# A change to a kernel

A Trainium2 kernel in raw Bass. Each change is traced through the code before it is run; then its result is given, and at the end why.

## The inputs

From the reference program:

~~~python
D_MODEL = 2048
BATCH = 1
SEQ = 256
DEPTH = 1
POOL_WINDOWS = (2, 4, 8, 16)
POOL_GROUPS = 4
POOL_WIDTH = D_MODEL // 2
POOL_GROUP_DIM = POOL_WIDTH // POOL_GROUPS
GLA_HEADS = 4
GLA_KEY_DIM = D_MODEL // 2
GLA_VALUE_DIM = D_MODEL
GLA_HEAD_K = GLA_KEY_DIM // GLA_HEADS
GLA_HEAD_V = GLA_VALUE_DIM // GLA_HEADS
GLA_GATE_RANK = 16
GLA_GATE_TAU = 16.0
GLA_CHUNK = 64
D_FF = -(-8 * D_MODEL // (3 * 256)) * 256
N_BRANCHES = 2
EPS = 1e-6
IN_SIZES = (POOL_WIDTH, GLA_KEY_DIM, GLA_KEY_DIM, GLA_VALUE_DIM, GLA_GATE_RANK, GLA_VALUE_DIM, N_BRANCHES * D_MODEL)
D_IN = sum(IN_SIZES)
DEPTH_2 = 2
MEM_TOKENS = 256
ROPE_THETA = 10000.0
Q_BLOCK = 128
MLA_HEADS = D_MODEL // 256
QK_NOPE_DIM = 128
QK_ROPE_DIM = 64
QK_HEAD_DIM = QK_NOPE_DIM + QK_ROPE_DIM
V_HEAD_DIM = 128
Q_LORA_RANK = D_MODEL // 4
KV_LORA_RANK = D_MODEL // 8
MLA_WIDTH = MLA_HEADS * V_HEAD_DIM
CONV_WIDTH = D_MODEL // 4
CONV_K = 3
MEM_HEADS = 4
MEM_HEAD_DIM = D_MODEL // 16
def setup_inputs(seed=0):
    out = dict(first_inputs(seed))
    for name, value in second_inputs(seed + 1).items():
        if name != "x":
            out[name + "_2"] = value
    return out
def setup_inputs(seed=0):
    import zlib
    import numpy as np
    out = dict(_drawn_inputs(seed))
    spreads = {}
    factors = {'b_branch_gates': 8.0,
     'q_norm_g_2': 8.0,
     'kv_norm_g_2': 8.0,
     'mem_norm_g_2': 8.0,
     'post_norm_g_2': 3.627}
    for name, (base, spread) in spreads.items():
        noise = np.random.default_rng([zlib.crc32(name.encode()), seed]).standard_normal(out[name].shape)
        drawn = base * np.exp(spread * noise) if base else spread * noise
        out[name] = __import__('jax').numpy.asarray(drawn.astype(out[name].dtype))
    for name, factor in factors.items():
        out[name] = (out[name] * factor).astype(out[name].dtype)
    return out
~~~

## The kernel

This version passes the check below. Parts that the changes do not touch are left out, as marked.

~~~python
from contextlib import ExitStack
import numpy as np
import concourse.bass as bass
from concourse import mybir
F32 = mybir.dt.float32
F32R = mybir.dt.float32r
I32 = mybir.dt.int32
ACT = mybir.ActivationFunctionType
ALU = mybir.AluOpType
AX = mybir.AxisListType
T = 256
DM = 2048
# ... lines 13 to 67 left out
def weight_groups(a):
# ... lines 69 to 109 left out
    for l in range(2):
# ... lines 111 to 113 left out
        def uq(j):
            add(f"uq{l}{j}", "qlT", w_q, 384 * j, 384, range(4), ev=("a", 2))
        def ukv(j):
# ... lines 117 to 140 left out
class Plan:
# ... lines 142 to 144 left out
        self.first, self.end, self.evac, self.slabs, self.slab_at = {}, {}, {}, [], []
        self.split, self.loaded = [], []
# ... lines 147 to 164 left out
        self.steps = n
        J = len(self.slabs)
        self.slot = [j % NSPLIT if j < J - NLAST // 2 else NSPLIT + j - (J - NLAST // 2) for j in range(J)]
    def ahead(self, step):
        if not step:
            return 0
        j = self.slab_at[min(step, self.steps) - 1]
# ... lines 172 to 180 left out
SQ = counted([*((f"h{h}", 2) for h in range(4)), ("wo0", 2), ("wo1", 2), ("wo2", 2), ("wo3", 2),
              ("r0", 8), *((f"d{c}", 2) for c in range(4)), ("r1", 8),
              *((f"{n}0", 2) for n in ("ql", "kv")), *((f"o0{c}", 2) for c in range(4)), ("r2", 8),
              *((f"{n}1", 2) for n in ("ql", "kv")), *((f"o1{c}", 2) for c in range(4))])
RS = counted([("x", 1), *((f"h{h}{i}", 1) for h in range(4) for i in range(2)), ("mem", 1), ("wo", 1), ("r0", 1),
              ("ffn", 1), ("r1", 1), ("ql0", 1), ("kv0", 1), ("lay0", 1), ("r2", 1), ("ql1", 1), ("kv1", 1),
              ("lay10", 1), ("lay11", 1)])
SC = {"wo": 2, "ffn": 4, "lay0": 6, "lay1": 8}
RP = counted([("tab", 21), *(x for l in range(2) for x in ((f"kv{l}", 7), *((f"uq{l}{j}", 6) for j in range(4))))])
BETWEEN = ("mv1", "mk1")
ADDS, TURNS = (4, 6, 8, 11), 9
MEM_FROM, MEM_LOADS, MEM_SPLITS = ("d30", "o00"), ((-16, -15, 6, 10), (4, 5, 14, 20)), ((1, 5, 12, 16), (8, 12, 20, 26))
# ... lines 193 to 202 stand in the diff
    def __init__(self, engine):
        self.engine, self.seen = engine, {}
    def wait_ge(self, sem, value):
        if self.seen.get(id(sem), 0) < value:
            self.seen[id(sem)] = value
            self.engine.wait_ge(sem, value)
class Memory:
    pass
def buffers(nc, ctx):
    m = Memory()
    base = 1152
    def at(name, shape, off, dt=F32):
        return nc.alloc_sbuf_tensor_at(name, shape, dt, offset=base + int(off * 1024))
    def halves(name, nk, off_h, off_l):
        return at(name + "h", [128, nk, T], off_h, F32R), at(name + "l", [128, nk, T], off_l, F32R)
    RA, RB, RC = 68, 100, 132
    m.pm = [ctx.enter_context(nc.psum_tensor(f"pm{i}", [128, 2, 512], F32)) for i in range(2)]
    m.pb = {i: ctx.enter_context(nc.psum_tensor(f"pb{i}", [128, 512], F32)) for i in (4, 5, 6, 7)}
# ... lines 221 to 273 left out
    m.MST = [at("mst0", [128, 2, 512], 188), at("mst1", [128, 2, 512], RC + 44)]
    m.memA = [halves("memA0", 8, RA, RA + 16), halves("memA1", 8, RA + 8, 208)]
    m.memB = [halves("memB0", 8, RC + 44, RC + 60), halves("memB1", 8, RC + 52, RC + 68)]
    m.memS = [[at(f"memS{n}{i}", [128, 4, T], o) for i, o in enumerate((first, 4.5))] for n, first in ((0, 196), (1, 208))]
    m.facc = at("facc", [128, 2, DM], RC + 16)
    m.FST = [at(f"fst{i}", [128, 2, 512], RC + 32 + 4 * i) for i in range(2)]
    m.fT = [halves("fT0", 12, RA, RA + 12), halves("fT1", 12, RC + 40, RC + 52)]
# ... lines 281 to 285 left out
    m.yT = halves("yT", 16, RA, RA + 16)
    m.qlT = halves("qlT", 4, RA + 8, RA + 24)
    m.kvT = halves("kvT", 2, RA + 6, RA + 22)
    m.qT = [halves(f"qT{i}", 2, RC + 16 + 4 * i, RC + 18 + 4 * i) for i in range(2)]
    m.qTr = [halves(f"qTr{i}", 1, RC + 24 + 2 * i, RC + 25 + 2 * i) for i in range(2)]
    m.kT = [halves(f"kT{i}", 2, RC + 28 + 4 * i, RC + 30 + 4 * i) for i in range(2)]
    m.qmT = halves("qmT", 4, RC + 28, RC + 32)
    m.mkS = halves("mkS", 4, RC + 36, RC + 40)
    m.vt = at("vt", [128, 2, 8, 128], RC + 36)
    m.gates = [at(f"gt{i}", [128, 2, 512], RC + 44 + 4 * i) for i in range(4)]
# ... lines 296 to 301 stand in the diff
    m.rtmp = [at(f"rt{i}", [128, 2, 2, 32], 220 + 0.5 * i) for i in range(4)]
    m.cosT = at("cosT", [128, 2, 32], 222)
    m.sinT = at("sinT", [128, 2, 32], 222.25)
    m.invf = at("invf", [128, 32], 222.5)
    m.posi = at("posi", [128, 2], 222.625, I32)
    m.WO2 = at("WO2", [128, 2, DM], RC + 16)
    m.BC3 = at("BC3", [128, DM], RC + 36)
    m.uT = [at(f"uT{l}", [128, 4, T], 200 + 8 * l) for l in range(2)]
    m.cT = [at(f"cT{l}", [128, 4, T], 204 + 8 * l) for l in range(2)]
    m.acts = {"hT": m.hT, "paT": m.paT, "mixT": m.mixT, "memT": m.memT, "x2T": m.x2T, "fT0": m.fT[0], "fT1": m.fT[1],
              "xT3": m.xT3, "qlT": m.qlT, "kvT": m.kvT, "yT": m.yT}
# ... lines 313 to 316 left out
    m.neg_half, m.pf, m.ones, m.first = stat(2), stat(2), stat(1), stat(1)
# ... lines 318 to 345 left out
def piece(k):
    return next(i for i, (_, end) in enumerate(PIECES) if k < end)
def ready(p, act, k, layer):
    if act in ("hT", "x2T", "xT3"):
        n = {"hT": 0, "x2T": 0, "xT3": 16 * (layer + 1)}[act]
        return ("hT_l" if act == "hT" else "xt_l"), n + k + 1
    if act in ("paT", "oT"):
        return act + "_l", k + 1
    if act == "mixT":
        return "mix_l", k // 2 + 1
    if act in ("memT", "memA", "memB"):
        return "mem_l", k // 4 + 1 if act == "memT" else {"memA": 4, "memB": 20}[act] + k + 1
    if act in ("qlT", "kvT"):
        return act[:2] + "_l", (4 if act == "qlT" else 2) * layer + k + 1
# ... lines 360 to 366 stand in the diff
    x_in = a["x"].rearrange("b (h p) d -> p (b h) d", p=128)
    def load(j):
        g, kts, _ = p.slabs[j]
        r = m.raw[j % NRAW][:, 0:len(kts) * g.n].rearrange("p (k n) -> p k n", n=g.n)
        o = 0
        for ap, n in g.cols:
            if j >= NRAW:
                w.wait_ge(s["lo"], p.split[j - NRAW])
            e.dma_start(r[:, :, o:o + n], ap[kts[0] * 128:(kts[-1] + 1) * 128, :].rearrange("(k p) n -> p k n", p=128)
                        ).then_inc(s[f"raw{j % NRAW}"], 16)
            o += n
    def load_x(i):
        k = slice(*PIECES[i])
        e.dma_start(m.xT[:, k, :], a["xT"][:, k, :]).then_inc(s[f"d_t{i}"], 16)
    def spread(dst, src):
        e.dma_start(dst[:, :], src.broadcast_to([128, DM])).then_inc(s["d_bc"], 16)
    def memory_again(n):
        for c in range(4):
# ... lines 385 to 391 stand in the diff
                w.wait_ge(s["f_l"], 22)
            e.dma_start(m.memS[n][c % 2][:, :, :], a["memT"][:, 4 * c:4 * c + 4, :]).then_inc(s[f"d_m{c}"], 16)
    def across(src, sem, at0, waits):
        for a in range(4):
            for r in range(4):
                if r % 2 == 0:
                    yield at0 + 2 * a + r // 2
# ... lines 399 to 402 left out
    def background():
# ... lines 404 to 433 left out
        w.wait_ge(s["mm"], p.end["ya3"])
# ... lines 435 to 441 left out
        for c in range(4):
            yield 483 + 3 * c
            w.wait_ge(s["mm"], p.end["yb3"])
# ... lines 445 to 450 left out
        w.wait_ge(s["mm"], p.end["mv0"])
        spread(m.BC2, a["norm_ffn_post"])
        yield from memory_again(0)
        for l in range(2):
            yield p.first[f"ql{l}"] + ROUNDS[5][2] + 2
            w.wait_ge(s["pv"], 12 * l + 12)
# ... lines 457 to 465 left out
    bg = background()
    due = next(bg)
    step = 0
    for j in range(NRAW, len(p.slabs)):
        while p.ahead(step) < j - NRAW:
            step += 1
        while due < step:
            due = next(bg, p.steps)
        load(j)
    while due < p.steps:
        due = next(bg, p.steps)
# ... lines 477 to 521 left out
def tensor_program(nc, s, m, p):
    e = nc.tensor
    w = Waits(e)
    pb, ident = m.pb, m.ident
    bank = {}
# ... lines 527 to 529 left out
    def turn(b, j, src):
        w.wait_ge(s["d_id"], 16)
        for half in range(2):
            o = j * T + half * 128
            ins = e.transpose(pb[b][:, o:o + 128], src[half], ident[:, :])
        return ins
    def turn_pair(b, src, f0):
        for j in range(2):
            ins = turn(b, j, [src[:, half, (f0 + j) * 128:(f0 + j + 1) * 128] for half in range(2)])
        return ins
    def row_sums(at0, src, sem, value, done, stat):
# ... lines 541 to 544 left out
        for half in range(2):
            ins = e.matmul(pb[5][:, half:half + 1], src[:, half * 128:half * 128 + 128], m.ones, start=True, stop=True)
        ins.then_inc(s[done], 1)
        bank[5] = ("st_v", RS[stat])
    def pool(c):
        for i in range(2):
# ... lines 551 to 555 left out
            for f in range(2):
# ... lines 557 to 559 left out
                ins = e.matmul(pb[4 + i][:, o + 128:o + T], late, win[:, 1, 128:T], start=False, stop=True,
                               skip_group_check=True)
            ins.then_inc(s["pool_m"], 1)
        for i in range(2):
# ... lines 564 to 567 left out
            for f in range(2):
                o, cols = pb[4 + i][:, f * T:(f + 1) * T], slice(f * 128, (f + 1) * 128)
                for h in range(2):
# ... lines 571 to 573 left out
                    ins = e.matmul(o, wh[:, cols], dl, start=False, stop=(h == 1))
# ... lines 575 to 587 left out
    def head(h):
        V, E = m.HV[h], m.E
        at0 = p.end[f"v{h}"]
# ... lines 591 to 594 left out
        for half in range(2):
            for ft in range(2):
                c0, o = h * 256 + ft * 128, half * 256 + ft * 128
                ins = e.matmul(pb[4][:, o:o + 128], m.la[:, half, c0:c0 + 128], m.cM[:, half * 128:half * 128 + 128],
                               start=True, stop=True)
        ins.then_inc(s["sc_m"], 1)
        bank[4] = ("g_c", 2 * h + 1)
        for i in range(2):
# ... lines 603 to 605 left out
            for j in range(4):
                for ft in range(2):
                    ins = e.matmul(pb[4 + i][:, j * 128:j * 128 + 128], E[:, 4 * i + j, 0, ft, :], E[:, 4 * i + j, 1, ft, :],
                                   start=(ft == 0), stop=(ft == 1))
            ins.then_inc(s["lev_m"], 1)
# ... lines 611 to 614 left out
        for half, of in ((0, ((0, 0),)), (1, ((2, 0), (1, 1)))):
            for i, (block, rows) in enumerate(of):
                for n, (x, y) in enumerate(((0, 0), (0, 1), (1, 0))):
                    ins = e.matmul(pb[4 + half][:, :], m.ATS[x][:, block, :], V[y][:, rows, :], start=(i == 0 and n == 0),
                                   stop=(block < 2 and n == 2))
            ins.then_inc(s["av_m"], 1)
        bank[4], bank[5] = ("on_d", 2 * h + 1), ("on_d", 2 * h + 2)
# ... lines 622 to 629 left out
    def mk_turns(l):
        for i in range(2):
# ... lines 632 to 634 left out
            turn_pair(6 + i, m.MST[l], 2 * i).then_inc(s["mk_t"], 1)
# ... lines 636 to 644 left out
    def lat_turns(l, name, n, at0):
        S = m.S2[S2_OF[name]]
# ... lines 647 to 654 left out
    def attention(l, r, which):
        idx = 2 * (6 * l + r)
        if which == 0:
# ... lines 658 to 660 left out
            if r < 2:
# ... lines 662 to 664 left out
                for ln in range(2):
                    h = 2 * r + ln
                    for qh in range(2):
# ... lines 668 to 670 left out
                        ins = e.matmul(o, m.qmT[1][:, h, qs], m.mkS[0][:, h, :], start=False, stop=True)
                    ins.then_inc(s["sc"], 1)
            else:
# ... lines 674 to 676 left out
                w.wait_ge(s["ev_d"], p.evac[f"ukv{l}{r - 2}"])
                (qh_, ql_), (kh_, kl_) = m.qT[j], m.kT[j]
                for ln in range(2):
                    for qh in range(2):
                        o, qs = pb[4 + ln][:, qh * T:qh * T + T], slice(qh * 128, qh * 128 + 128)
# ... lines 682 to 685 left out
                        ins = e.matmul(o, m.qTr[j][ln][:, 0, qs], m.kpeT[1][:, 0, :], start=False, stop=True)
                    ins.then_inc(s["sc"], 1)
        if which == 1:
            for ln in range(2):
                free(6 + ln)
                w.wait_ge(s["ex"], 2 * (idx + ln) + 2)
                for kk in range(2):
                    ins = turn(6 + ln, kk, [m.P[ln][:, qh, kk * 128:kk * 128 + 128] for qh in range(2)])
                ins.then_inc(s["pt_t"], 1)
                bank[6 + ln] = ("pt_c", idx + ln + 1)
        if which == 2:
            for ln in range(2):
                h = 2 * r + ln if r < 2 else 2 * (r - 2) + ln
                w.wait_ge(s["pt_c"], idx + ln + 1)
                for qh in range(2):
                    for kk in range(2):
                        v = m.mv[l][:, kk, h * 128:h * 128 + 128] if r < 2 else m.vt[:, kk, h, :]
                        ins = e.matmul(pb[4 + ln][:, qh * 128:qh * 128 + 128], m.PT[ln][:, kk, qh * 128:qh * 128 + 128], v,
# ... lines 704 to 715 stand in the diff
        w.wait_ge(s["ev_a"], p.evac[f"uq{l}{j}"])
        for f in range(2):
            ins = turn(6, f, [S[:, half, f * 192:f * 192 + 128] for half in range(2)])
        ins.then_inc(s["uq_t"], 1)
        bank[6] = ("uq_l", 4 * l + j + 1)
    def uqr_turn(l, j):
        free(7)
        w.wait_ge(s["rp"], RP[f"uq{l}{j}"])
        turn(7, 0, [m.rope_o[:, half, :] for half in range(2)]).then_inc(s["uqr_t"], 1)
        bank[7] = ("uqr_l", 2 * (4 * l + j + 1))
    def layer(l):
        L = p.first[f"ql{l}"]
        yield from lat_turns(l, "ql", 2, L + 19)
        yield from lat_turns(l, "kv", 1, L + 39)
        yield L + 41
        free(7)
        w.wait_ge(s["rp"], RP[f"kv{l}"])
        turn(7, 0, [m.kpd[:, half, :] for half in range(2)]).then_inc(s["kp_t"], 1)
        bank[7] = ("kp_l", l + 1)
        for i in range(2):
            yield L + 50 + 2 * i
            free(6 + i)
            w.wait_ge(s["ev_a"], p.evac[f"qm{l}"])
            turn_pair(6 + i, m.S2[S2_OF["qm"]], 2 * i).then_inc(s["qm_t"], 1)
# ... lines 740 to 770 left out
        for i in range(2):
            yield L + 186 + i
            free(6 + i)
            w.wait_ge(s["ev_d"], p.evac[f"gb{l}_"])
            turn_pair(6 + i, m.gates[2], 2 * i).then_inc(s["gb_t"], 1)
            bank[6 + i] = ("gbm", 2 * l + i + 1)
    def background():
        yield from row_sums(20, m.xsum, "xrd", 5, "xss", "x")
        yield from pool(0)
        yield from pool(1)
        yield from decay()
        for h in range(4):
            yield from head(h)
        yield from mix_turns()
        yield from row_sums(522, m.msum, "mrd", 5, "mss", "mem")
        yield from mk_turns(0)
        yield from residual_turns(0, [p.end["wo3"] + 21 + i for i in range(8)])
        for l in range(2):
            yield from residual_turns(l + 1, [p.first[BETWEEN[l]] + TURNS + 2 * i for i in range(8)])
            if l:
                yield from mk_turns(1)
            yield from layer(l)
    w.wait_ge(s["warm"], 1)
    for _ in range(9):
        e.matmul(pb[4][:, :], m.warm[:, 0:128], m.warm[:, :], start=True, stop=True)
    bg = background()
    due = next(bg)
    n = 0
    for i, g in enumerate(p.groups):
# ... lines 800 to 803 left out
        for k in g.kts:
            while due <= n:
                due = next(bg, p.steps)
            j = p.slab_at[n]
            h, l = m.wh[p.slot[j]], m.wl[p.slot[j]]
            if k == g.kts[0] and i >= 2:
                before = p.groups[i - 2]
# ... lines 811 to 826 left out
            at0 = (n - p.slabs[j][2]) * g.n
            c = slice(at0, at0 + g.n)
            first, last = k == g.kts[0], k == g.kts[-1]
            if g.swap:
# ... lines 831 to 834 left out
                ins = e.matmul(o, hs, al[:, kk, :], start=False, stop=last)
            elif n == 0:
                for x, y, sem in ((ah, h, "hi"), (al, h, "hT_l"), (ah, l, "lo")):
                    w.wait_ge(s[sem], 1)
                    for half in range(2):
                        ins = e.matmul(acc[:, half, :], x[:, 0, half * 128:half * 128 + 128], y[:, c], start=(sem == "hi"),
                                       stop=False)
            elif g.name.startswith("ukv"):
# ... lines 843 to 848 left out
                for half in range(2):
# ... lines 850 to 852 left out
                    ins = e.matmul(o, al[:, kk, t], h[:, c], start=False, stop=last, skip_group_check=True)
            else:
                for half in range(1 if g.name == LAST else 2):
# ... lines 856 to 859 left out
                    ins = e.matmul(o, al[:, kk, t], h[:, c], start=False, stop=last)
            if g.name != LAST:
                ins.then_inc(s["mm"], 1)
            elif last:
                ins.then_inc(s["half"], 1)
            n += 1
    while due < p.steps:
        due = next(bg, p.steps)
    g = p.g[LAST]
    acc = m.pm[p.groups.index(g) % 2]
    for i, k in enumerate(g.kts):
# ... lines 871 to 875 left out
        e.matmul(acc[:, 1, :], al[:, k, 128:T], h[:, c], start=False, stop=(k == g.kts[-1])).then_inc(s["mm"], 1)
def scalar_program(nc, s, m, xT, lead, p):
# ... lines 878 to 885 left out
    e.activation(m.first, m.ones, ACT.Copy).then_inc(s["sq0"], 1)
# ... lines 887 to 894 left out
    def view(b, n=2):
        return m.pb[b][:, 0:n * T].rearrange("p (n t) -> p n t", t=T)
    def heads_copied(h):
# ... lines 898 to 900 left out
        e.activation(m.HQ[h][:, :, :, :].rearrange("p h f (a t) -> p f h a t", a=4),
                     m.across[:, :, 0:2, :, :].rearrange("p a f h t -> p f h a t"), ACT.Copy).then_inc(s["qk_c"], 1)
        for half in range(2):
            e.activation(m.HK[h][:, 1 - half, :, :].rearrange("p f (a t) -> p f a t", a=4),
                         m.across[:, :, 2:4, half, :].rearrange("p a f t -> p f a t"), ACT.Copy).then_inc(s["qk_c"], 1)
# ... lines 906 to 911 left out
    def high_gain(b, dst, k0, gname, g0, sem):
        w.wait_ge(s["d_gain"], 16)
        for j in range(2):
            e.activation(dst[:, k0 + j, :], view(b)[:, j, :], ACT.Copy, scale=m.gcol(gname, g0 + j)).then_inc(s[sem], 1)
    def taken(i, name, dst, func=ACT.Copy, scale=None, n=512):
        acc = m.pm[p.groups.index(p.g[name]) % 2]
        w.wait_ge(s["mm"], p.end[name])
# ... lines 919 to 921 left out
    def out_squares(name, key, c):
        acc = m.pm[p.groups.index(p.g[name]) % 2]
        w.wait_ge(s["mm"], p.end[name])
        for half in range(2):
            squares(acc[:, half, :], m.ssq[key][:, half * 4 + c:half * 4 + c + 1])
    def out_last(name, dst):
        acc = m.pm[p.groups.index(p.g[name]) % 2]
        for half in range(2):
            e.activation(dst[:, half, part(3)], acc[:, half, :], ACT.Copy).then_inc(s["ev_a"], 1)
    def attention(l, r, which):
        idx = 2 * (6 * l + r)
        if which == 0:
            for ln in range(2):
# ... lines 935 to 957 stand in the diff
        taken(0, f"uq{l}{j}", m.S2[S2_OF[key]], scale=f"ql{l}", n=384)
    def uq_copy(l, j):
        w.wait_ge(s["uq_t"], 4 * l + j + 1)
        if j >= 2:
            w.wait_ge(s["sc"], 12 * l + 2 * j + 2)
        e.activation(m.qT[j % 2][0][:, :, :], view(6), ACT.Copy).then_inc(s["uq_c"], 1)
    def uqr_copy(l, j):
        w.wait_ge(s["uqr_t"], 4 * l + j + 1)
        if j >= 2:
            w.wait_ge(s["sc"], 12 * l + 2 * j + 2)
        for ln in range(2):
            rows = slice(64 * ln, 64 * ln + 64)
            e.activation(m.qTr[j % 2][ln][rows, 0, :], m.pb[7][rows, 0:T], ACT.Copy).then_inc(s["uqr_c"], 1)
    def ukv_taken(l, j):
        name = f"ukv{l}{j}"
        acc = m.pm[p.groups.index(p.g[name]) % 2]
        w.wait_ge(s["mm"], p.end[name])
        w.wait_ge(s["sc"], 12 * l + 4)
        w.wait_ge(s["pv"], 12 * l + 4)
        if j >= 2:
            w.wait_ge(s["sc"], 12 * l + 2 * j + 2)
        e.activation(m.vt[:, :, 2 * j:2 * j + 2, :], acc[:, 1, :].rearrange("p (a h d) -> p a h d", a=2, h=2), ACT.Copy
# ... lines 980 to 982 left out
    def gate_taken(l, g):
        w.wait_ge(s["rstd"], RS[f"r{l + 1}"])
        if l:
            w.wait_ge(s["ys"], 24)
            w.wait_ge(s["gb_t"], 2)
            w.wait_ge(s["mk_t"], 4)
        taken(0, f"gt{l}{g}", m.gates[g], ACT.Silu, f"r{l + 1}")
    def memory_high(n, c):
        yield p.first[MEM_FROM[n]] + MEM_SPLITS[n][c]
        if n:
            w.wait_ge(s["ys"], 24)
            w.wait_ge(s["gb_t"], 2)
        else:
            w.wait_ge(s["mm"], p.end["d23"])
# ... lines 997 to 1000 left out
    def residual_high(r, i, b, gname, over):
        w.wait_ge(s["xt_t"], 8 * r + i + 1)
        w.wait_ge(s["mm"], p.end[over])
# ... lines 1004 to 1008 left out
    def layer(l):
        L = p.first[f"ql{l}"]
# ... lines 1011 to 1019 left out
        if l:
            for i in range(2):
                yield L + 10 + 2 * i
                w.wait_ge(s["mem_l"], 36)
                w.wait_ge(s["mk_t"], 2 + i + 1)
                e.activation(m.mkT[1][:, 2 * i:2 * i + 2, :], view(6 + i), ACT.Copy).then_inc(s["mk_c"], 1)
# ... lines 1026 to 1028 left out
        if l:
            w.wait_ge(s["u_t"], 2)
            w.wait_ge(s["uq_t"], 4)
        taken(0, f"ql{l}", m.S2[0], scale=f"r{r}")
        for half in range(2):
            w.wait_ge(s["ev_a"], p.evac[f"ql{l}"])
            squares(m.S2[0][:, half, :], m.ssq[f"ql{l}"][:, half:half + 1])
        for i in range(2):
            yield L + 20 + i
            w.wait_ge(s["ql_t"], 2 * l + i + 1)
# ... lines 1039 to 1041 left out
        for half in range(2):
            w.wait_ge(s["ev_a"], p.evac[f"kv{l}"])
            squares(m.S2[1][:, half, 0:256], m.ssq[f"kv{l}"][:, half:half + 1])
        yield L + 37
        w.wait_ge(s["rstd"], RS[f"kv{l}"])
# ... lines 1047 to 1050 left out
        w.wait_ge(s["kv_t"], l + 1)
# ... lines 1052 to 1144 left out
    def background():
# ... lines 1146 to 1184 left out
        for h in range(4):
# ... lines 1186 to 1205 left out
            G = m.pb[4][:, :].rearrange("p (h f t) -> p h f t", h=2, f=2)
# ... lines 1207 to 1228 left out
            e.activation(m.ATS[0][:, :, :], m.AT[:, :, :], ACT.Copy).then_inc(s["a_h"], 1)
# ... lines 1230 to 1233 left out
        for c in range(4):
            for br in range(2):
                yield p.end[f"g{'ab'[br]}{c}"] + 2
                G = m.ring[2 * (c % 2) + br]
# ... lines 1238 to 1242 left out
            for i in range(2):
# ... lines 1244 to 1249 left out
                e.activation(m.mixT[0][:, 4 * c + 2 * i:4 * c + 2 * i + 2, :],
                             view(6 + i) if c == 3 else m.turned[:, 2 * i:2 * i + 2, :], ACT.Copy).then_inc(s["mix_h"], 1)
# ... lines 1252 to 1258 left out
        for c in range(4):
            yield 500 + 2 * c
            w.wait_ge(s["mm"], p.end["gb3"])
            w.wait_ge(s[f"d_m{c}"], 16)
            e.activation(m.memT[0][:, 4 * c:4 * c + 4, :], m.memR[c][:, :, :], ACT.Copy).then_inc(s["mem_h"], 1)
# ... lines 1264 to 1276 left out
        for i in range(2):
            yield p.end["mk0"] + 3 + 2 * i
            w.wait_ge(s["mk_t"], i + 1)
            e.activation(m.mkT[0][:, 2 * i:2 * i + 2, :], view(6 + i), ACT.Copy).then_inc(s["mk_c"], 1)
# ... lines 1281 to 1285 left out
        for q, (c0, n) in enumerate(PARTS):
            for c in range(c0, c0 + n):
                yield p.end[f"fg{c}"]
                w.wait_ge(s["rstd"], RS["r0"])
                if c >= 2:
                    w.wait_ge(s["f_t"], c - 1)
                taken(0, f"fg{c}", m.FST[c % 2], ACT.Silu, "r0")
                for i in range(2):
                    yield p.end[f"fu{c}"] + 10 + i
                    k = 4 * (c - c0) + 2 * i
                    w.wait_ge(s["mm"], p.end["mv0"] if q < 2 else p.end[f"d{q - 2}3"])
                    w.wait_ge(s["sq"], SQ["r0"])
                    w.wait_ge(s["f_t"], c + 1)
                    e.activation(m.fT[q % 2][0][:, k:k + 2, :], m.turned[:, 2 * i:2 * i + 2, :], ACT.Copy
                                 ).then_inc(s["f_h"], 1)
            if q == 1:
                for c in range(4):
                    yield p.end[f"d0{c}"]
                    acc = m.pm[p.groups.index(p.g[f"d0{c}"]) % 2]
                    w.wait_ge(s["mm"], p.end[f"d0{c}"])
                    w.wait_ge(s["xr"], 8)
                    e.activation(m.facc[:, :, part(c)], acc[:, :, :], ACT.Copy).then_inc(s["ev_a"], 1)
        for c in range(4):
            yield from memory_high(0, c)
            yield p.end[f"d3{c}"] + (c < 3)
            w.wait_ge(s["ev_d"], p.evac[f"d3{c}"])
            for half in range(2):
# ... lines 1313 to 1326 stand in the diff
            w.wait_ge(s["mm"], p.end["gb1_"])
        elif j >= NSPLIT:
            w.wait_ge(s["mm"], p.slab_end(j - NSPLIT))
        if g.swap:
            e.activation(six(h, len(kts)), once(r, len(kts)), ACT.Copy).then_inc(s["hi"], 1)
        elif g.gain is None:
            n = len(kts) * g.n
            e.activation(h[:, 0:n], r[:, 0:n], ACT.Copy).then_inc(s["hi"], 1)
        else:
            for i, k in enumerate(kts):
                c = slice(i * g.n, (i + 1) * g.n)
                e.activation(h[:, c], r[:, c], ACT.Copy, scale=m.gcol(g.gain, k)).then_inc(s["hi"], 1)
    while due <= p.steps:
        due = next(bg, p.steps + 1)
def vector_program(nc, s, m, p):
# ... lines 1342 to 1344 left out
    def view(b, n=2):
        return m.pb[b][:, 0:n * T].rearrange("p (n t) -> p n t", t=T)
    def turn(src, at0, sem, written, value):
        yield at0
        w.wait_ge(s[written], value)
        for row in range(4):
            of = src[32 * row:32 * row + 32, :, :].rearrange("p h (k r c) -> p h k r c", r=4, c=32)
            for r in range(4):
                if r % 2 == 0:
                    yield at0 + 2 * row + r // 2
                to = m.turned[32 * r:32 * r + 32, :, :].rearrange("p k (h a t) -> p h k a t", h=2, a=4)
                ins = e.transpose(to[:, :, :, row, :], of[:, :, :, r, :])
        ins.then_inc(s[sem], 1)
# ... lines 1358 to 1360 left out
    def low_across(h):
        w.wait_ge(s["d_gain"], 16)
        for k in range(4):
            w.wait_ge(s["oT_h"], 4 * h + k + 1)
            for half in range(2):
                hi, lo = (x[:, k, half * 128:half * 128 + 128].rearrange("p (a t) -> p a t", a=4) for x in m.oT[h])
                ins = e.scalar_tensor_tensor(lo, m.across[:, :, k, half, :], m.gcol("gla", k), hi.bitcast(F32), ALU.mult,
                                             ALU.subtract)
            ins.then_inc(s["oT_l"], 1)
    def low_turned(i, dst, k0, after, value, sem):
        w.wait_ge(s[after], value)
        e.tensor_tensor(dst[1][:, k0:k0 + 2, :], m.turned[:, 2 * i:2 * i + 2, :], dst[0][:, k0:k0 + 2, :].bitcast(F32),
                        ALU.subtract).then_inc(s[sem], 1)
    def low(b, dst, k0, n, after, value, sem):
        w.wait_ge(s[after], value)
        e.tensor_tensor(dst[1][:, k0:k0 + n, :], view(b, n), dst[0][:, k0:k0 + n, :].bitcast(F32), ALU.subtract
                        ).then_inc(s[sem], 1)
    def low_gain(b, dst, k0, gname, g0, after, value, sem):
        w.wait_ge(s["d_gain"], 16)
        w.wait_ge(s[after], value)
        for j in range(2):
            e.scalar_tensor_tensor(dst[1][:, k0 + j, :], view(b)[:, j, :], m.gcol(gname, g0 + j),
                                   dst[0][:, k0 + j, :].bitcast(F32), ALU.mult, ALU.subtract).then_inc(s[sem], 1)
# ... lines 1384 to 1408 left out
    def token_variance(name, sem):
        w.wait_ge(s[sem], 1)
        e.tensor_scalar(m.var[name], m.pb[5][:, 0:2], 1.0 / DM, EPS, ALU.mult, ALU.add).then_inc(s["st_v"], 1)
# ... lines 1412 to 1445 left out
    def residual(l, tag, src, before):
        r, F = l + 1, p.first[BETWEEN[l]]
        for c in range(4):
# ... lines 1449 to 1453 left out
            w.wait_ge(s[before[0]], before[1])
# ... lines 1455 to 1462 left out
    def memory_low(n, c):
        yield p.first[MEM_FROM[n]] + MEM_SPLITS[n][c] + 1
        piece = (m.memA, m.memB)[n][c // 2]
        if n:
            w.wait_ge(s["u_t"], 2)
            w.wait_ge(s["uq_t"], 4)
# ... lines 1469 to 1475 left out
    def rope(src, dst, heads, first):
# ... lines 1477 to 1483 left out
        w.wait_ge(s["rp"], first)
# ... lines 1485 to 1488 left out
        w.wait_ge(s["rp"], first + 2)
        e.tensor_tensor(d1, v[0], v[1], ALU.subtract).then_inc(s["rp"], 1)
        w.wait_ge(s["rp"], first + 4)
        e.tensor_tensor(d2, v[2], v[3], ALU.add).then_inc(s["rp"], 1)
    def rope_tables():
        n = [0]
        def step(fn, *args):
# ... lines 1496 to 1499 left out
        an, q, qh, r = (m.rtmp[i][:, 0, :, :] for i in range(4))
        ql, mk = m.rtmp[0][:, 1, :, :], m.rtmp[1][:, 1, :, :]
# ... lines 1502 to 1524 left out
        step(e.tensor_scalar, r, r, pi, -pi, ALU.min, ALU.max)
    def attention(l, r, which):
        idx = 2 * (6 * l + r)
        scale = 128.0 ** -0.5 if r < 2 else 192.0 ** -0.5
        for ln in range(2):
            n = idx + ln
            mx, nb, ls, rl = m.lane[ln]
            if which == 0:
                w.wait_ge(s["sc"], n + 1)
                e.tensor_reduce(mx, m.pb[4 + ln][:, :].rearrange("p (a k) -> p a k", a=2), AX.X, ALU.max
                                ).then_inc(s["mx"], 1)
                w.wait_ge(s["mx"], 2 * n + 1)
                e.tensor_scalar(nb, mx, -scale, None, ALU.mult).then_inc(s["mx"], 1)
            if which == 1:
                w.wait_ge(s["ex"], 2 * n + 2)
                e.reciprocal(rl, ls).then_inc(s["rl"], 1)
            if which == 2:
                w.wait_ge(s["pt_t"], n + 1)
                e.tensor_copy(m.PT[ln][:, :, :], m.pb[6 + ln][:, :].rearrange("p (k t) -> p k t", k=2)
                              ).then_inc(s["pt_c"], 1)
            if which == 3:
                h = 2 * r + ln if r < 2 else 2 * (r - 2) + ln
                g = 3 if r < 2 else h // 4
# ... lines 1548 to 1560 stand in the diff
        for ln in range(2):
            rows, other = slice(64 * ln, 64 * ln + 64), slice(64 - 64 * ln, 128 - 64 * ln)
            q = m.qTr[j % 2][ln]
            w.wait_ge(s["uqr_c"], 2 * (4 * l + j) + ln + 1)
            e.tensor_tensor(q[other, 0, :], m.pb[7][rows, 0:T], q[rows, 0, :].bitcast(F32), ALU.subtract
                            ).then_inc(s["uqr_l"], 1)
    def uq_rope(l, j):
        S = m.S2[S2_OF[f"uq{j}"]][:, :, 0:384].rearrange("p a (h d) -> p a h d", h=2)
        O = m.rope_o[:, :, :].rearrange("p a (h d) -> p a h d", h=2)
        w.wait_ge(s["ev_a"], p.evac[f"uq{l}{j}"])
        if l or j:
            w.wait_ge(s["uqr_t"], 4 * l + j)
        rope((S[:, :, :, 128:160], S[:, :, :, 160:192]), (O[:, :, :, 0:32], O[:, :, :, 32:64]), 2, RP[f"uq{l}{j}"] - 6)
    def layer(l):
        L = p.first[f"ql{l}"]
        yield p.end[f"ql{l}"]
        variance(f"ql{l}", 512, SQ[f"ql{l}"], False)
        for i in range(2):
            yield L + 20 + i
            low_gain(6 + i, m.qlT, 2 * i, f"q{l}", 2 * i, "ql_h", 4 * l + 2 * i + 2, "ql_l")
        yield p.end[f"kv{l}"]
        variance(f"kv{l}", 256, SQ[f"kv{l}"], False)
        kp = m.S2[1][:, :, 256:320].rearrange("p h (o d) -> p h o d", o=1)
        kd = m.kpd[:, :, 0:64].rearrange("p h (o d) -> p h o d", o=1)
        w.wait_ge(s["ev_a"], p.evac[f"kv{l}"])
        if l:
            w.wait_ge(s["sc"], 12)
        rope((kp[:, :, :, 0:32], kp[:, :, :, 32:64]), (kd[:, :, :, 0:32], kd[:, :, :, 32:64]), 1, RP[f"kv{l}"] - 7)
        w.wait_ge(s["rp"], RP[f"kv{l}"] - 1)
# ... lines 1590 to 1600 left out
        for r in range(6):
# ... lines 1602 to 1619 left out
            if r == 5:
                yield p.end[f"xi{l}"]
                acc = banks(f"xi{l}")
                w.wait_ge(s["mm"], p.end[f"xi{l}"])
                w.wait_ge(s["ev_a"], p.evac[f"gc{l}"])
# ... lines 1625 to 1634 left out
            if 1 <= r <= 4:
# ... lines 1636 to 1638 left out
                e.tensor_tensor(k[1][:, :, :], acc[:, 0, :].rearrange("p (n t) -> p n t", n=2), k[0][:, :, :].bitcast(F32),
                                ALU.subtract).then_inc(s["ev_d"], 1)
# ... lines 1641 to 1643 left out
        for ft in range(4):
# ... lines 1645 to 1652 left out
            before, after = (strided(m.uT[l], ft * T + o, (d, 2), (1, 127)) for o, d in ((1, 127), (0, 129)))
# ... lines 1654 to 1701 left out
    def head(h):
        at0 = p.end[f"v{h}"]
        E, AT, G = m.E, m.AT, m.G
# ... lines 1705 to 1713 left out
        for n, (l, mm) in enumerate(WORKED):
# ... lines 1715 to 1726 left out
            if l != 6:
                to = strided(G, 256 + mm - 1, (257, 2), (2 * mm, 128 // mm), (0, mm))
# ... lines 1729 to 1734 left out
        for n, (l, mm) in enumerate(WORKED):
# ... lines 1736 to 1829 left out
    def background():
# ... lines 1831 to 1857 left out
        for c in range(4):
# ... lines 1859 to 1871 left out
            for br in range(2):
# ... lines 1873 to 1875 left out
                w.wait_ge(s["mm"], p.end[name])
# ... lines 1877 to 1892 left out
        for c in range(3):
            yield p.end[f"wo{c}"]
            scaled_out(f"wo{c}", m.WO, c, m.BC, 16, SQ[f"wo{c}"])
            if c == 1:
                for i in range(4):
                    yield 501 + 2 * i
                    w.wait_ge(s["mem_h"], i + 1)
                    e.tensor_tensor(m.memT[1][:, 4 * i:4 * i + 4, :], m.memR[i][:, :, :],
                                    m.memT[0][:, 4 * i:4 * i + 4, :].bitcast(F32), ALU.subtract).then_inc(s["mem_l"], 1)
# ... lines 1902 to 1920 left out
        for q, (c0, n) in enumerate(PARTS):
            for c in range(c0, c0 + n):
                yield p.end[f"fu{c}"]
                acc, S = banks(f"fu{c}"), m.FST[c % 2]
                w.wait_ge(s["mm"], p.end[f"fu{c}"])
# ... lines 1926 to 1933 left out
            for d in ((1,) if q == 2 else (2, 3) if q == 3 else ()):
                for c in range(4):
# ... lines 1936 to 1940 left out
                    w.wait_ge(s["mm"], p.end[name])
# ... lines 1942 to 1948 left out
                    if d == 3 and c < 3:
                        yield p.end[name] + 1
                        w.wait_ge(s["sq"], SQ[f"d{c}"])
                        w.wait_ge(s["d_bc"], 32)
                        for half in range(2):
                            e.tensor_tensor(m.facc[:, half, part(c)], m.facc[:, half, part(c)], m.BC2[:, part(c)], ALU.mult
                                            ).then_inc(s["fs_d"], 1)
        variance("ffn", DM, SQ["d3"])
        yield from residual(0, "ffn", m.facc, ("fs_d", 6))
        yield from layer(0)
# ... lines 1959 to 1972 stand in the diff
            e.tensor_tensor(six(l, len(kts)), once(r, len(kts)), six(h, len(kts)).bitcast(F32), ALU.subtract
                            ).then_inc(s["lo"], 1)
        elif g.gain is None:
            n = len(kts) * g.n
            e.tensor_tensor(l[:, 0:n], r[:, 0:n], h[:, 0:n].bitcast(F32), ALU.subtract).then_inc(s["lo"], 1)
        else:
            w.wait_ge(s["d_gain"], 16)
            for i, k in enumerate(kts):
                c = slice(i * g.n, (i + 1) * g.n)
                e.scalar_tensor_tensor(l[:, c], r[:, c], m.gcol(g.gain, k), h[:, c].bitcast(F32), ALU.mult, ALU.subtract
                                       ).then_inc(s["lo"], 1)
    while due <= p.steps:
        due = next(bg, p.steps + 1)
def build(nc, a, cst, cpool, gains, out):
    with ExitStack() as ctx:
# ... lines 1988 to 1997 left out
        def _(sync):
# ... lines 1999 to 2040 left out
~~~

## The check

Each version is built for the chip and then run in the instruction-level simulator with its race detector on. The run must end, and the outputs must be finite and agree with the reference within bounds. A version can fail by a data race, a semaphore race, a deadlock, NaN or inf, wrong values, a read of memory that it has not written, or a refusal by the build. The simulator fills memory that was never written with NaN and refuses most reads of bytes that still belong to an earlier tile.

## Change 1, to the kernel above

~~~diff
--- before.py
+++ after.py
@@ -193,10 +193,11 @@
 ROUNDS = ((56, 60, 63, 69), (70, 74, 77, 81), (96, 100, 103, 107), (118, 122, 125, 129), (140, 144, 147, 151),
           (158, 162, 165, 169))
 UQ_N, UQ_R = (71, 91, 113, 135), (79, 95, 117, 139)
-S2_OF = {"ql": 0, "kv": 1, "qm": 0, "uq0": 1, "uq1": 0, "uq2": 0, "uq3": 0, "gc": 0}
+RESULTS = ((1, 4, 12, 80, 100), (3, 4, 0, 128, 148), (4, 2, 4, 151, 164))
+S2_OF = {"ql": 0, "kv": 1, "qm": 0, "uq0": 0, "uq1": 0, "uq2": 0, "uq3": 0, "gc": 0}
 SEMAPHORES = """mm hi lo ev_a ev_d nh sq st_r st_v rstd scl sq0 warm xsq xrd xss msq mrd mss hT_h hT_l pool_m wp_h wp_l dT_h dT paT_h paT_l gu g_h la_m la_d la_a zq zo d_zq d_zo
 qk_c sc_m g_c sd sc_e e_m lev_m dg v_h at_d a_h av_m on_d oT_h oT_l sig mix_d mx_r mix_t mix_h mix_l mem_h mem_l rp rp_a xr xt_t
-xt_h xt_l mk_t mk_c f_t f_h f_l fs_d sc mx ex rl pt_t pt_c pv ys yt_t y_h y_l ql_t ql_h ql_l kv_t kv_h kv_l kp_t kp_c qm_t
+xt_h xt_l mk_t mk_c f_t f_h f_l fs_d sc mx ex rl pt_t pt_c pv ys yq yt_t y_h y_l ql_t ql_h ql_l kv_t kv_h kv_l kp_t kp_c qm_t
 qm_c qm_l mk_h mk_l kp_l uq_t uq_c uq_l uqr_t uqr_c uqr_l kv_s uk_c u_t u_c cv_d gb_t gbm c_h c_l half d_id d_t0 d_t1 d_t2 d_t3 d_t4 d_t5 d_t6 d_gain d_pm d_wp d_wgu d_bg
 d_cm d_bi0 d_bi1 d_bc d_pos d_m0 d_m1 d_m2 d_m3 d_x d_out""".split() + [f"raw{i}" for i in range(NRAW)]
 class Waits:
@@ -296,6 +297,8 @@
     m.S2 = [at(f"s2{i}", [128, 2, 512], RC + 60 + 4 * i) for i in range(2)]
     m.P = [at("P0", [128, 2, T], 4.5), at("P1", [128, 2, T], 6.5)]
     m.PT = [at("PT0", [128, 2, T], 8.5), at("PT1", [128, 2, T], 216)]
+    m.yS = at("yS", [128, 4, 2, 128], RC + 64)
+    m.yR = [at(f"yR{l}", [128, 4, T], (208, 200)[l]) for l in range(2)]
     m.kpeT = halves("kpeT", 1, 10.5, 218)
     m.kpd = at("kpd", [128, 2, 128], 218)
     m.rope_o = at("rope_o", [128, 2, 128], 219)
@@ -360,7 +363,7 @@
     if k in (8, 9, 10, 11):
         return "c_l", 2 * layer + (k - 8) // 2 + 1
     r, ln = ((k - 12) // 2, k % 2) if k >= 12 else (2 + k // 2, k % 2)
-    return "y_l", 12 * layer + 2 * r + ln + 1
+    return "y_l", 5 * layer + (r // 2 + 1 if r < 5 else 4 + ln)
 def sync_program(nc, s, m, a, cst, cpool, gains, out, p):
     e = nc.sync
     w = Waits(e)
@@ -385,7 +388,7 @@
             yield p.first[MEM_FROM[n]] + MEM_LOADS[n][c]
             if n:
                 w.wait_ge(s["mm"], p.end["mv1"])
-                w.wait_ge(s["yt_t"], 12)
+                w.wait_ge(s["y_l"], 5)
             if c >= 2:
                 w.wait_ge(s["mem_l"], 16 * n + 4 + 4 * (c - 1))
             elif n == 0 and c == 1:
@@ -704,12 +707,12 @@
                                        start=(kk == 0), stop=(kk == 1))
                 ins.then_inc(s["pv"], 1)
                 bank[4 + ln] = ("ys", 2 * (idx + ln) + 2)
-        if which == 3:
+        if which == 3 and r == 5:
             for ln in range(2):
                 free(6 + ln)
                 w.wait_ge(s["ys"], 2 * (idx + ln) + 2)
                 turn(6 + ln, 0, [m.P[ln][:, qh, 0:128] for qh in range(2)]).then_inc(s["yt_t"], 1)
-                bank[6 + ln] = ("y_l", idx + ln + 1)
+                bank[6 + ln] = ("y_l", 5 * l + 4 + ln)
     def uq_turn(l, j):
         S = m.S2[S2_OF[f"uq{j}"]]
         free(6)
@@ -935,23 +938,29 @@
                 nb, ls = m.lane[ln][1], m.lane[ln][2]
                 scale = 128.0 ** -0.5 if r < 2 else 192.0 ** -0.5
                 w.wait_ge(s["mx"], 2 * (idx + ln) + 2)
-                if idx:
-                    w.wait_ge(s["yt_t"], idx + ln - 1)
+                if r:
+                    w.wait_ge(s["pt_t"], idx + ln - 1)
+                else:
+                    w.wait_ge(s["yt_t"], 2 * l)
                 for qh in range(2):
                     e.activation(m.P[ln][:, qh, :], m.pb[4 + ln][:, qh * T:qh * T + T], ACT.Exp, bias=nb[:, qh:qh + 1],
                                  scale=scale, accum_out=ls[:, qh:qh + 1]).then_inc(s["ex"], 1)
-        if which == 1:
+        if which == 1 and r == 5:
             for ln in range(2):
-                k = 12 + 2 * r + ln if r < 2 else 2 * (r - 2) + ln
-                if k in (6, 7):
-                    w.wait_ge(s["mm"], p.end[f"ukv{l}3"])
-                w.wait_ge(s["yt_t"], idx + ln + 1)
-                e.activation(m.yT[0][:, k:k + 1, :], view(6 + ln, 1), ACT.Copy).then_inc(s["y_h"], 1)
+                w.wait_ge(s["mm"], p.end[f"ukv{l}3"])
+                w.wait_ge(s["yt_t"], 2 * l + ln + 1)
+                e.activation(m.yT[0][:, 6 + ln:7 + ln, :], view(6 + ln, 1), ACT.Copy).then_inc(s["y_h"], 1)
+    def results():
+        for l in range(2):
+            for u, (_, n, k0, _, split) in enumerate(RESULTS):
+                yield p.first[f"ql{l}"] + split
+                w.wait_ge(s["yq"], 3 * l + u + 1)
+                e.activation(m.yT[0][:, k0:k0 + n, :], m.yR[l][:, 0:n, :], ACT.Copy).then_inc(s["y_h"], 1)
     def uq_taken(l, j):
         key = f"uq{j}"
-        before = {"uq0": ("kv_t", l + 1), "uq1": ("qm_t", 2 * l + 2), "uq2": ("uq_t", 4 * l + 2),
+        before = {"uq0": ("qm_t", 2 * l + 2), "uq1": ("uq_t", 4 * l + 1), "uq2": ("uq_t", 4 * l + 2),
                   "uq3": ("uq_t", 4 * l + 3)}[key]
-        roped = {"uq0": f"kv{l}", "uq1": f"kv{l}", "uq2": f"uq{l}1", "uq3": f"uq{l}2"}[key]
+        roped = {"uq0": f"kv{l}", "uq1": f"uq{l}0", "uq2": f"uq{l}1", "uq3": f"uq{l}2"}[key]
         w.wait_ge(s["rstd"], RS[f"ql{l}"])
         w.wait_ge(s[before[0]], before[1])
         w.wait_ge(s["rp"], RP[roped])
@@ -1313,14 +1322,16 @@
                 squares(m.facc[:, half, part(c)], m.ssq["ffn"][:, half * 4 + c:half * 4 + c + 1])
         for l in range(2):
             yield from layer(l)
-    bg = background()
-    due = next(bg)
+    bg, side = background(), results()
+    due, due_side = next(bg), next(side)
     step = 0
     for j, (g, kts, _) in enumerate(p.slabs):
         while p.ahead(step) < j:
             step += 1
         while due < step:
             due = next(bg, p.steps + 1)
+        while due_side < step:
+            due_side = next(side, p.steps + 1)
         r, h = m.raw[j % NRAW], m.wh[p.slot[j]]
         w.wait_ge(s[f"raw{j % NRAW}"], p.loaded[j])
         if p.slot[j] >= NSPLIT:
@@ -1548,13 +1559,29 @@
                 w.wait_ge(s["pv"], n + 1)
                 w.wait_ge(s["rl"], n + 1)
                 w.wait_ge(s["ev_a"], p.evac[f"gt{l}{g}"])
+                w.wait_ge(s["kv_t"], l + 1)
                 for qh in range(2):
-                    e.scalar_tensor_tensor(m.P[ln][:, qh, 0:128], m.pb[4 + ln][:, qh * 128:qh * 128 + 128], rl[:, qh:qh + 1],
+                    y = m.P[ln][:, qh, 0:128] if r == 5 else m.yS[:, 2 * (r % 2) + ln, qh, :]
+                    e.scalar_tensor_tensor(y, m.pb[4 + ln][:, qh * 128:qh * 128 + 128], rl[:, qh:qh + 1],
                                            m.gates[g][:, qh, (h % 4) * 128:(h % 4) * 128 + 128], ALU.mult, ALU.mult
                                            ).then_inc(s["ys"], 1)
-            if which == 4:
-                k = 12 + 2 * r + ln if r < 2 else 2 * (r - 2) + ln
-                low(6 + ln, m.yT, k, 1, "y_h", n + 1, "y_l")
+            if which == 4 and r == 5:
+                low(6 + ln, m.yT, 6 + ln, 1, "y_h", 5 * l + 4 + ln, "y_l")
+    def results():
+        for l in range(2):
+            L = p.first[f"ql{l}"]
+            for u, (r, n, k0, at0, split) in enumerate(RESULTS):
+                for i in range(16):
+                    yield L + at0 + (i if n == 4 else i // 2)
+                    w.wait_ge(s["ys"], 4 * (6 * l + r + 1))
+                    a, c = i // 4, i % 4
+                    to = m.yR[l][32 * c:32 * c + 32, 0:n, :].rearrange("p n (h a t) -> p n h a t", h=2, a=4)
+                    ins = e.transpose(to[:, :, :, a, :], m.yS[32 * a:32 * a + 32, 0:n, :, 32 * c:32 * c + 32])
+                ins.then_inc(s["yq"], 1)
+                yield L + split + 2
+                w.wait_ge(s["y_h"], 5 * l + u + 1)
+                e.tensor_tensor(m.yT[1][:, k0:k0 + n, :], m.yR[l][:, 0:n, :], m.yT[0][:, k0:k0 + n, :].bitcast(F32),
+                                ALU.subtract).then_inc(s["y_l"], 1)
     def uq_low(l, j):
         low(6, m.qT[j % 2], 0, 2, "uq_c", 4 * l + j + 1, "uq_l")
     def uqr_low(l, j):
@@ -1959,14 +1986,16 @@
         yield from residual(1, "lay0", m.WO2, ("ev_d", p.evac["o02"]))
         yield from layer(1)
         last_halves()
-    bg = background()
-    due = next(bg)
+    bg, side = background(), results()
+    due, due_side = next(bg), next(side)
     step = 0
     for j, (g, kts, _) in enumerate(p.slabs):
         while p.ahead(step) < j:
             step += 1
         while due < step:
             due = next(bg, p.steps + 1)
+        while due_side < step:
+            due_side = next(side, p.steps + 1)
         r, h, l = m.raw[j % NRAW], m.wh[p.slot[j]], m.wl[p.slot[j]]
         w.wait_ge(s["hi"], p.split[j])
         if g.swap:
~~~

### Trace

1. Hunks in order.
- Constants: adds `RESULTS` (round, n, k0, at0, split); moves uq0 from S2[1] to S2[0]; adds semaphore `yq`.
- buffers: `yS` at RC+64 (196 to 200 KiB); `yR[0]` at 208, `yR[1]` at 200, 4 KiB each.
- ready(): `y_l` now 5 per layer.
- sync: the memS[1] loads wait `y_l` 5 instead of `yt_t` 12.
- PE: `yt` turns (banks 6, 7) only for r == 5.
- scalar attention: P is guarded by `pt_t` or `yt_t`; y copies only for r == 5; new `results`; new uq0 and uq1 guards; side generator in the main loop.
- vector: ys goes to yS for r < 5, with a `kv_t` wait; new `results` with 16 block transposes per unit; side generator.

2. Values first. For r < 5, ys writes `m.yS[:, 2 * (r % 2) + ln, qh, :]`. Unit 0 runs after round 1 with n=4, k0=12: slots 0..3 are rounds 0 and 1, so k = 12..15, equal to the old 12+2r+ln. Unit 1 covers rounds 2 and 3, k 0..3. Unit 2 covers round 4, slots 0 and 1, k 4 and 5. Round 5 keeps k 6 and 7. Block i=6 has a=1, c=2: input partitions 32..63, columns 64..95; output partitions 64..95, tokens h*128+32+t. So yR[32c+x, n, h*128+32a+t] = yS[32a+t, n, h, 32c+x], the wanted transpose. All 16 blocks fill yR[0:n] before its read. Both operands have shape [32, n, 2, 32], and the existing `turn` uses the same form of operand.

3. `y_l` counts. Per layer there are three unit subtracts plus two round-5 subtracts, 5. ready(): k 12..15 give 1, k 0..3 give r=2 or 3, so 2; k 4 and 5 give 3; k 6 and 7 give 4 and 5. For layer 1 add 5. `y_h` also has 3+2, and the waits are 5l+u+1 and 5l+4+ln. `yq` is 3l+u+1 and `yt_t` is 2l+ln+1. The counts agree.

4. Can emission order break those counts? The loop drains bg to `step`, then side. The scalar's unit 2 split is at L+164; its round-5 copy needs the PE turn at ROUNDS[5][3] = 169. A reversal needs one jump of step across about six values, so a very long slab. On vector it is L+166 against a subtract after that copy. The slab lengths and exact yields are left out; nothing printed shows such a jump.

5. Does vector wait for its own later work? `w.wait_ge(s["ys"], 4 * (6 * l + r + 1))` sits at L+80, L+128, L+151, where PE's pv is at 77, 125, 147. If vector's ys of rounds 1, 3, 4 were emitted after those, vector would stop for ever. PE's old consumer was at 81, 129, 151, so the ys should be due in the gap; bg goes first at equal steps. The yields of lines 1602 to 1619 are left out, so this stays a residual risk.

6. yS reuse. Round 2's pv is at 103, after unit 0's last transpose at 80+15=95. Round 4's pv is at 147, after unit 1's 143. Both are on vector, eight or more steps apart. The transposes wait `ys` for their read-after-write, which matters because the Trainium skill's VectorE page warns that the DRAIN does not make a same-engine read-after-write safe.

7. yS aliases S2[1] (RC+60+4). In layer 0, S2[1] now holds only kv. Its readers include the squares, the PE turns and the vector rope. The new `kv_t` wait covers PE; the scalar squares precede it through sq and rstd; the rope is earlier on vector itself. In layer 1 kv1 is written to S2[1] after its matmuls, which follow the o0 groups that waited `y_l` 5, so unit 2's transposes of layer 0 are done. memB0's low half is at 192 to 200, written by vector in `memory_low(1, c)`, after the transposes in vector order.

8. yR[0] at 208 aliases memA1 low, memS[1][0] and uT[1]. memA1 was read by mv1's matmuls; yR's first write follows ys, hence pv from later PE work, and the Trainium skill states that matmuls complete in program order. The memS[1] DMA waits `y_l` 5; that is all five increments of layer 0, each subtract having waited for the scalar read through `y_h`. uT[1] belongs to layer 1. yR[1] at 200 aliases uT[0] and memB1 low: layer 0's convolution is past, and mk1 comes before ql1. Buffers on the left-out lines cannot be checked here.

9. yR between units: unit 1's transposes overwrite what scalar read for unit 0. Vector waited `y_h` 5l+1 at L+102, before L+128. For unit 2: 150 before 151. Step 4's order matters here too, but these items lie in one generator, so the order is fixed.

10. P. At round r > 0 exp waits `pt_t` idx+ln-1. For r=3, l=0, ln=1: idx 6, value 6, which is round 2's second turn (4+1+1). PE is the only reader of P in rounds below 5. Round 5's ys into P follows pv, which follows pt_c and pt_t. Layer 1's r=0 waits `yt_t` 2, both layer-0 turns. memS[1][1] at 4.5 covers P0 and P1; `y_l` 5 implies those turns.

11. The dropped per-round `yt_t` wait also ordered the lanes. Exp writes ls, read by the earlier reciprocal. Exp waits `mx` 2(idx+ln)+2; that mx follows sc, and PE's sc waits bank 4+ln on `ys` of the previous round, issued after `w.wait_ge(s["rl"], n + 1)`. This closes.

12. uq0 into S2[0]: qm was its occupant, and `qm_t` 2l+2 covers both turns. ql's readers precede. uq1 now waits `uq_t` 4l+1 and the rope of uq0. Could that block PE? uq0 turns at L+71 and its rope_o at 79, while uq1 turns only at 91; what uq0's turn needs is earlier. uq2 and uq3 already worked so in S2[0].

13. Banks 6 and 7: after rounds 0..4 the tag stays `pt_c`, which is the last reader. After round 5 `y_l` 5l+4+ln guards the u turns at L+171 and L+173. The unit writes to yT k 0..5 and 12..15 come later than the former copies.

14. Sync at o00+4 waiting `y_l` 5: that is met from work at about L+171, ahead of the gb turns at L+186, so no load behind it should be needed. The side generators end at L1+166, with the o1 groups still to come, so the undrained tail loses nothing.

15. Legality: ys has one PSUM input; the yR subtract has both SBUF inputs at partition 0; the transposes have one input each.

16. The riskiest new access is the DMA into memS[1][0] over yR[0], closed by `w.wait_ge(s["y_l"], 5)`. What remains is the emission order of steps 4 and 5, a deadlock if wrong, with the constants placed in plausible gaps. The forecast is a pass.

Verdict before the run: it passes the check (chance of passing: 77 in 100).

### Result

The version failed with a data race.

~~~text
RaceCondition: Single-core race (core 0)
WRITE(yR0_215) without proper synchronization with prior op READ(yR0_215) which is DVE instruction #1531, but this WRITE is only synchronized with DVE instructions through #1530.
Prior Instruction I-20019 : DVE TensorTensor wait:S[y_h]>=2 out=[dt.float32r@yTl_182_set:[[4096, 128], [1, 1024]]] in=[dt.float32@yR0_215_set:[[1024, 128], [1, 1024]], dt.float32@yTh_181_set:[[4096, 128], [1, 1024]]] op=AluOpType.subtract  update:S[y_l]++1
Current Instruction I-20023 : DVE StreamTranspose wait:S[ys]>=20 out=[dt.float32@yR0_215_set:[[1024, 32], [128, 4], [1, 32]]] in=[dt.float32@yS_214_set:[[1024, 32], [128, 4], [1, 32]]] 
~~~

## Trying a fix

The message names two vector instructions on `yR0`. The prior read waits `y_h` 2 = 5·0+1+1, so it is unit 1's subtract. The current write waits `ys` 20 = 4·(4+1), so it is a unit 2 transpose. The subtract is due at L+148+2 = L+150, the transposes from L+151. Round 4's `pv` is due at 147, so its last `ys` likely precedes the subtract, and that wait proves only #1530, not #1531. Step 9 covers scalar's read and the issue order, not completion of vector's own read. The change's reuse of `m.yR[l]` set this off. A repair must wait for the preceding subtract's own increment, `y_l` 5l+u. In the transpose loop this covers every unit of both layers, unit 1 included, without moving `RESULTS`.

~~~diff
--- before.py
+++ after.py
@@ -1575,4 +1575,5 @@
                     yield L + at0 + (i if n == 4 else i // 2)
                     w.wait_ge(s["ys"], 4 * (6 * l + r + 1))
+                    w.wait_ge(s["y_l"], 5 * l + u)
                     a, c = i // 4, i % 4
                     to = m.yR[l][32 * c:32 * c + 32, 0:n, :].rearrange("p n (h a t) -> p n h a t", h=2, a=4)
~~~

Before unit u the preceding subtract brings `y_l` to 5l+u, so unit 2 of layer 0 waits for 2, exactly the unfinished read. That subtract is emitted earlier in the same generator, and layer 0's round-5 subtracts come long before layer 1's units, so no deadlock should follow. `Waits` drops the repeats and the zero wait. The remaining risk is a second fault that this stop hid, in round 5, the memory reloads or layer 1; a pass is likelier. Chance of passing: 82 in 100.

The patched version passed the check.

The run confirms that the race is gone and that no further fault stops the check; it was not run on a chip. The patch cures the fault: unit 2's transposes now wait for the completion of unit 1's subtract. For the other units the run does not show that the wait was needed. The try's "must" is too strict: the message counts vector instructions "through #1530", so a wait on a later vector instruction's increment would cover the subtract as well. Unit 1's `ys` wait likely did so for unit 0's subtract, since round 3's `pv` is due at 125 and that subtract at L+102. No further place to mend shows in the printed code.

## Why change 1 failed

The rule comes from the message: program order on VectorE alone does not count; a write there over an earlier read needs a wait or an explicit drain that covers that read. Before the change PE's turns rewrote banks 6 and 7, and `bank[6 + ln] = ("y_l", idx + ln + 1)` held each rewrite behind vector's read. Chip harm is unclear: the Trainium skill's VectorE page measures same-engine reads after writes, and this is a write after a read.

The trace in hindsight. Step 9 went wrong. It reached the exact pair, "For unit 2: 150 before 151", and closed it with "these items lie in one generator, so the order is fixed". That is issue order on one queue, taken for completion order without a check. Its other line, "Vector waited `y_h` 5l+1", orders scalar's read of yR, not the read made by the vector subtract itself. The printed code showed where to look: the sole wait in the transpose loop was on `ys`, while the subtract signals `y_l`. The yields that place round 4's `ys` are left out; the message shows that they came before the subtract.

Step 6 argues the same way for yS: "Both are on vector, eight or more steps apart" is a distance, not a wait. It is also miscounted, since from unit 1's 143 to round 4's pv at 147 is four steps. The patched version adds no wait there and passes, so other waits order that pair: `ys` waits for `pv`, and PE's pv waits for `pt_c`, which comes from a vector copy of the same round, due likely after the transposes. Step 7 also leans on vector order, in "the rope is earlier on vector itself" and "after the transposes in vector order"; the patched version adds no wait for those pairs either.

The risks of emission order left open in steps 4 and 5 did not stop the patched version. Step 6 asked for a wait for the read after a write on yS; step 9 did not ask for one for the write after a read on yR. Step 16 is wrong for the same reason: it says that only the emission order of steps 4 and 5 remains, while unit 2's overwrite was still open.

To carry over. When a change reuses one buffer for successive units on VectorE, find for each overwrite the semaphore wait that covers the same engine's last read of it; position in one generator or a step distance orders only issue, and the race detector does not accept it.
